# A change to a kernel

A Trainium2 kernel in raw Bass. Each change is traced through the code before it is run; then its result is given, and at the end why.

## The inputs

From the reference program:

~~~python
D_MODEL = 1024
BATCH = 1
SEQ = 256
DEPTH = 2
CHUNK = 64
D_MIX = D_MODEL
CONV_GROUPS = 8
CONV_GROUP_DIM = 64
W_CONV = CONV_GROUPS * CONV_GROUP_DIM
CONV_K = 3
LRU_HEADS = 8
LRU_HEAD_DIM = 64
W_LRU = LRU_HEADS * LRU_HEAD_DIM
LRU_CONV_K = 4
RG_C = 8.0
D_IN_TOT = 3 * W_CONV + 2 * W_LRU
D_FF = 3584
N_EXPERTS = 8
TOP_K = 2
N_DENSE = (DEPTH + 1) // 2
N_MOE = DEPTH // 2
EPS = 1e-6
RMS_EPS = 1e-6
SSD_WIDTH = D_MODEL
SSD_HEAD_DIM = 64
SSD_HEADS = SSD_WIDTH // SSD_HEAD_DIM
SSD_GROUPS = 2
SSD_HEADS_PER_GROUP = SSD_HEADS // SSD_GROUPS
SSD_STATE = 64
SSD_CONV = 4
SSD_CHUNK = 128
SSD_CONV_DIM = SSD_WIDTH + 2 * SSD_GROUPS * SSD_STATE
GLA_HEADS = 8
GLA_VALUE_WIDTH = D_MODEL
GLA_KEY_WIDTH = D_MODEL // 2
GLA_HEAD_K = GLA_KEY_WIDTH // GLA_HEADS
GLA_HEAD_V = GLA_VALUE_WIDTH // GLA_HEADS
GLA_GATE_RANK = 16
GLA_GATE_NORMALIZER = 16.0
GLA_CHUNK = 64
EVEN_IN_WIDTH = sum(EVEN_SPLITS)
EVEN_MIX_WIDTH = SSD_WIDTH + GLA_VALUE_WIDTH
MOBA_HEADS = 16
def setup_inputs(seed=0):
    out = dict(first_inputs(seed))
    for name, value in second_inputs(seed + 1).items():
        if name != "x":
            out[name + "_2"] = value
    return out
def setup_inputs(seed=0):
    import zlib
    import numpy as np
    out = dict(_drawn_inputs(seed))
    spreads = {}
    factors = {'lru_ba': 8.0,
     'lru_bx': 8.0,
     'even_conv_b_2': 4.085,
     'even_ssd_norm_2': 4.984,
     'even_gate_b_2': 3.949,
     'even_gla_norm_2': 7.942,
     'odd_norm_2': 8.0,
     'final_norm_2': 2.727}
    for name, (base, spread) in spreads.items():
        noise = np.random.default_rng([zlib.crc32(name.encode()), seed]).standard_normal(out[name].shape)
        drawn = base * np.exp(spread * noise) if base else spread * noise
        out[name] = jnp.asarray(drawn.astype(out[name].dtype))
    for name, factor in factors.items():
        out[name] = (out[name] * factor).astype(out[name].dtype)
    return out
~~~

## The kernel

This version passes the check below. Parts that the changes do not touch are left out, as marked.

~~~python
from contextlib import ExitStack
import concourse.bass as bass
from concourse import mybir
F32 = mybir.dt.float32
F32R = mybir.dt.float32r
I32 = mybir.dt.int32
ALU = mybir.AluOpType
ACT = mybir.ActivationFunctionType
AX_X = mybir.AxisListType.X
P = 128
D = 1024
S = 256
NT = S // P
KD = D // P
# ... lines 15 to 20 left out
RAW, SPL = 6, 3
UW = 2048
U_LRU0 = 0
U_FFN = U_LRU0 + 14
# ... lines 25 to 29 left out
C_NMIX, C_NFFN, C_CONV, C_LCONV, C_LCB, C_BA, C_BX, C_LAM = 0, 16, 32, 56, 88, 96, 104, 112
C_ENORM, C_ONORM, C_ECONV, C_ECB, C_SSDN, C_GB, C_GLAN = 0, 8, 16, 56, 66, 74, 78
R0, R1 = 120, 79
E_Z, E_XBC, E_DT, E_Q, E_K, E_V, E_LR, E_G = 0, 1024, 2304, 2320, 2832, 3344, 4368, 4384
def build(nc, a, out):
    with ExitStack() as ctx:
# ... lines 36 to 38 left out
        def sem(name):
            if name not in names:
                names[name] = ctx.enter_context(nc.semaphore(name))
            return names[name]
# ... lines 43 to 45 left out
        X = sb("X", [P, NT, D])
        hTf = sb("hTf", [P, KD, S])
        hhi = sb("hhi", [P, 2048], F32R)
        hlo = sb("hlo", [P, 2048], F32R)
        ya = sb("ya", [P, 4096], F32R)
        with nc.sbuf_tensor("gb", [P, 4096], F32) as gb:
            pass
        yb = sb("yb", [P, 4096], F32R)
        A = sb("arena", [P, 10752])
# ... lines 55 to 60 left out
        PT = sb("PT", [P, 2, P])
        m01 = sb("m01", [P, S])
        sm = sb("sm", [P, 256])
        tab = sb("tab", [P, 4], I32)
        ps = ctx.enter_context(nc.psum_tensor("ps", [P, 8, 512], F32))
        def ar(o, *shape):
            n = 1
            for s in shape:
                n *= s
            v = A[:, o:o + n]
            return v if len(shape) == 1 else v.rearrange(
                "p (a b) -> p a b" if len(shape) == 2 else "p (a b c) -> p a b c",
                **dict(zip("abc", shape)))
# ... lines 74 to 79 left out
        H = 8224
        HTOK = ar(H, NT, D)
        ssq, rst, tpow, mhalf = sm[:, 0:16], sm[:, 16:32], sm[:, 32:48], sm[:, 48:64]
        s8 = sm[:, 64:72]
        one_col = ones[:, 0:1]
        UP, UC, GG, CV, CO = ar(0, 4, 259), ar(1040, 4, S), ar(2064, 4, S), ar(3088, 4, 258), ar(4128, 4, S)
        RR, II, TT, YF = ar(5152, 4, S), ar(6176, 4, S), ar(7200, 4, S), ar(H, KD, S)
        GT = ar(0, 4, S)
# ... lines 88 to 97 left out
        w_in, w_out = a["w_in"], a["w_out"]
        ewi, ewo = a["even_w_in_2"][0], a["even_w_out_2"][0]
# ... lines 100 to 106 stand in the diff
        s_const = sem("consts_made")
        s_pt = sem("params_turned")
        s_ptc = sem("params_copied")
        s_par2, s_bd = sem("late_par_loaded"), sem("gate_w_loaded")
        N_PAR, N_PAR2, N_BD = 8, 14, 8
        block = ctx.enter_context(nc.Block())
        @block.sync
        def _(sp):
            def load(u, src):
                c, d = u
                if c >= RAW or not isinstance(d, int):
                    sp.wait_ge(w_lo, plus(c - RAW + 1, 6, d))
                dst = raw[:, c % RAW, :]
                if len(src.shape) == 3:
                    dst = dst.rearrange("p (k n) -> p k n", k=src.shape[1])
                sp.dma_start(dst, src).then_inc(w_loaded[c % RAW], 16)
# ... lines 123 to 131 stand in the diff
            def rows(o, src, pat):
                src = src.rearrange(pat, p=P)
                par(gb[o:o + src.shape[0], 2176:2304], src)
            def gate_weights():
                sp.wait_ge(sem("bd_zero"), 1)
                for l in range(2):
                    for m, w in enumerate((a["lru_wa"], a["lru_wx"])):
                        for r in range(2):
                            dst = gb[64 * r:64 * r + 64, 1024 * l + 512 * m:1024 * l + 512 * (m + 1)]
# ... lines 141 to 156 left out
                par(gb[:, 2112:2176].rearrange("p (k n) -> p k n", k=8), cols(a["w_router"][0], 0, NE, 0, 8))
# ... lines 158 to 166 stand in the diff
            load_group(U_FFN, fg, 0)
            load_group(U_FFN + 2, fu, 0)
            with_down = fd.rearrange("(q k p) n -> q p k n", k=2, p=P)
            with sp.Fori(1, NG) as g:
# ... lines 171 to 230 left out
            def link(ins):
                steps[0] += 1
                ins.then_inc(s_pool, 1)
                pool.wait_ge(s_pool, steps[0])
# ... lines 235 to 252 left out
                pool.wait_ge(sem("ssq_a"), SSQ_A[k])
# ... lines 254 to 264 left out
        def _(act):
            steps = [0]
            s_act = sem("act_step")
            def link(ins):
                steps[0] += 1
                ins.then_inc(s_act, 1)
                act.wait_ge(s_act, steps[0])
            def split(u):
                c, d = u
                if c >= U_END:
                    return
                act.wait_ge(w_loaded[c % RAW], plus(16 * (c // RAW + 1), 16, d))
                if c >= SPL or not isinstance(d, int):
                    act.wait_ge(w_used, plus(c - SPL + 1, 6, d))
                act.activation(hi_of(u), raw[:, c % RAW, :], ACT.Copy).then_inc(w_hi, 1)
            def after(c, d=0, n=1):
                for i in range(n):
                    split((c + i + SPL, d))
            def rows(o, src, pat):
                src = src.rearrange(pat, p=P)
                act.dma_start(A[o:o + src.shape[0], 0:128], src).then_inc(s_par, 16)
# ... lines 286 to 289 left out
            rows(C_LCB, a["lru_conv_b"], "l (c p) -> (l c) p")
# ... lines 291 to 300 stand in the diff
                act.wait_ge(sem("a_pt"), c2 + 1)
                if c2 >= 2:
                    act.wait_ge(sem("a_o"), c2 - 1)
                act.activation(gbv(768 * (c2 % 2), 2, 384), ps[:, 0:2, 0:384], ACT.Copy).then_inc(sem("a_ptc"), 1)
# ... lines 305 to 328 stand in the diff
                after(c0, n=2)
                used(c0 + 1)
                for b in range(2):
                    ins = act.activation(UP[:, 2 * b:2 * b + 2, 3:259], ps[:, b, :].rearrange("p (c t) -> p c t", c=2), ACT.Copy)
                ins.then_inc(sem("lru_ev"), 1)
# ... lines 334 to 342 stand in the diff
                                   bias=PT[:, 0, C_BA + 4 * l + c:C_BA + 4 * l + c + 1]).then_inc(sem("lru_r"), 1)
                act.wait_ge(sem("lru_gate"), 2 * l + 2)
                for c in range(4):
# ... lines 346 to 374 stand in the diff
            def hparts(g):
                act.wait_ge(sem("f_h"), g + 1)
                act.activation(ya[:, 0:1024], HF[:, :, :], ACT.Copy).then_inc(sem("f_hi"), 1)
# ... lines 378 to 382 left out
            with act.Fori(1, NG) as g:
                dd = act.snap(g - 1)
                after(U_FFN + 4, dd, 2)
                used(U_FFN + 5, dd)
                silu(g)
                after(U_FFN + 6, dd, 4)
# ... lines 389 to 399 stand in the diff
            act.activation(ar(256, NT, NE), ar(256, NT, NE), ACT.Exp).then_inc(sem("r_exp"), 1)
            XEh, HTh, Yh = ya[:, 0:1024], ya[:, 2048:2560], yb[:, 0:1024]
            MSG = ar(1024, 512)
            def gath_hi(k):
                act.wait_ge(sem("m_gth"), k + 1)
                act.activation(XEh, ps[:, 5:7, :].rearrange("p b n -> p (b n)"), ACT.Copy).then_inc(sem("m_xhi"), 1)
            def ht_hi(g):
                act.wait_ge(sem("m_tr"), g + 1)
                act.activation(HTh, ps[:, 4, :], ACT.Copy).then_inc(sem("m_hthi"), 1)
# ... lines 409 to 411 left out
            with act.Fori(0, njobs) as j:
# ... lines 413 to 428 left out
                used(U_MOE + 41, dj)
                act.activation(Yh, ps[:, 2:4, :].rearrange("p b n -> p (b n)"), ACT.Copy).then_inc(sem("m_yhi"), 1)
            dn = act.snap(njobs * NG)
# ... lines 432 to 438 stand in the diff
            for n in range(2):
# ... lines 440 to 442 left out
                act.activation(XP[:, 4 * n:4 * n + 4, 3:259], ps[:, 2 * n:2 * n + 2, :].rearrange("p b (c t) -> p (b c) t", c=2),
                               ACT.Copy).then_inc(sem("e_ev"), 1)
# ... lines 445 to 447 left out
            act.activation(XP[:, 8:10, 3:259], ps[:, 0, :].rearrange("p (c t) -> p c t", c=2), ACT.Copy).then_inc(sem("e_ev"), 1)
# ... lines 449 to 460 left out
            for h in range(2):
                act.wait_ge(sem("e_conv"), h + 1)
                lo, hi = ((0, 8), (8, 10))[h]
# ... lines 464 to 467 left out
            for q in range(8):
                act.wait_ge(sem("s_seg"), q + 1)
                mb = ar(9248 + 512 * (q % 2), 512)
                act.activation(mb, mb, ACT.Exp).then_inc(sem("s_exp"), 1)
            act.wait_ge(sem("x_ready"), 6)
            act.activation(ar(5152, 1024), ar(2592, 1024), ACT.Square, accum_out=ssq[:, 0:1]).then_inc(sem("ssq_a"), 1)
# ... lines 474 to 477 left out
            act.activation(Q, ps[:, 2:4, :].rearrange("p b (c t) -> p (b c) t", c=2), ACT.Copy, scale=0.125).then_inc(sem("e_ev"), 1)
            after(c, dn, 2)
            c += 2
            used(c - 1, dn)
# ... lines 482 to 488 stand in the diff
            act.activation(TMP, TMP, ACT.Ln, bias=1.0).then_inc(sem("g_ln"), 1)
# ... lines 490 to 492 left out
            act.activation(Q1, TMP, ACT.Exp, scale=1.0 / 16).then_inc(sem("g_e"), 1)
            act.activation(K1, TMP, ACT.Exp, scale=-1.0 / 16).then_inc(sem("g_e"), 1)
# ... lines 495 to 504 left out
            act.activation(sm[:, 192:208].rearrange("p (a b) -> p a b", b=4),
                           GC.rearrange("p c (n t) -> p c n t", t=64)[:, :, :, 63], ACT.Exp, scale=1.0 / 16).then_inc(sem("g_e"), 1)
            act.wait_ge(sem("g_e"), 4)
            act.activation(GC, GC, ACT.Exp, scale=1.0 / 16).then_inc(sem("g_e"), 1)
            v_group(c + 2, 1)
            c += 4
            for n in range(2):
# ... lines 512 to 515 left out
                if n == 0:
                    act.wait_ge(sem("t_lo"), 10)
# ... lines 518 to 528 stand in the diff
                c += 2
                used(c - 1, dn)
                b = 2 * (n % 2)
                kind, half = n // 2, n % 2
                if kind < 2:
                    ins = act.activation((MQ, MK)[kind][:, 4 * half:4 * half + 4, :],
                                         ps[:, b:b + 2, :].rearrange("p b (c t) -> p (b c) t", c=2), ACT.Copy,
                                         scale=0.125 if kind == 0 else 1.0)
# ... lines 537 to 541 left out
            for c2 in range(8):
                PB = ar(8192 + 768 * (c2 % 2), 2, 384)
                act.wait_ge(sem("a_max"), c2 + 1)
                for r in range(2):
                    for i in range(NT):
                        v = PB[:, r, 0:128] if i == 0 else PB[:, r, 128:384]
                        k = 4 * c2 + 2 * i + r
                        ins = act.activation(v, v, ACT.Exp, bias=gbv(2048, 32)[:, k:k + 1],
                                             accum_out=gbv(2080, 32)[:, k:k + 1])
                ins.then_inc(sem("a_exp"), 1)
# ... lines 552 to 558 stand in the diff
        @block.vector
        def _(dve):
            steps = [0]
            s_dve = sem("dve_step")
            def link(ins):
                steps[0] += 1
                ins.then_inc(s_dve, 1)
                dve.wait_ge(s_dve, steps[0])
            def tt(o, x, y, op):
                return dve.tensor_tensor(o, x, y, op)
            def split(u):
                c, d = u
                if c >= U_END:
                    return
                dve.wait_ge(w_hi, plus(c + 1, 6, d))
                dve.tensor_tensor(lo_of(u), raw[:, c % RAW, :], hi_of(u).bitcast(F32), ALU.subtract).then_inc(w_lo, 1)
            def after(c, d=0, n=1):
                for i in range(n):
                    split((c + i + SPL, d))
            def used(c, d=0):
                dve.wait_ge(w_used, plus(c + 1, 6, d))
            def log1p_half(x, o, t, n):
# ... lines 581 to 586 left out
                for k in (11, 9, 7, 5, 3):
# ... lines 588 to 598 stand in the diff
                dve.tensor_tensor_reduce(junk, src, src, 1.0, 0.0, ALU.mult, ALU.add, ssq[:, 1:2]).then_inc(sem("ssq_v"), 1)
            def normed(k, src):
# ... lines 601 to 621 stand in the diff
                for i in range(NT):
                    for h in range(2):
                        ins = tt(X[:, i, 512 * h:512 * (h + 1)], X[:, i, 512 * h:512 * (h + 1)], ps[:, 4 + 2 * i + h, :], ALU.add)
                ins.then_inc(sem("x_ready"), 1)
                xr[0] += 1
                dve.wait_ge(sem("x_ready"), xr[0])
# ... lines 628 to 630 left out
            def bank2(b):
                return ps[:, b:b + 2, :].rearrange("p b (c t) -> p (b c) t", c=2)
            def lru(l, c0):
# ... lines 634 to 636 left out
                dve.wait_ge(sem("lru_ev"), 3 * l + 1)
# ... lines 638 to 648 left out
                after(c0 + 2, n=2)
                dve.wait_ge(sem("lru_ev"), 3 * l + 2)
# ... lines 651 to 663 stand in the diff
                link(ins)
                for k in range(1, 3):
# ... lines 666 to 693 stand in the diff
            log1p_half(sm[:, 80:88], sm[:, 88:96], TS1, 8)
# ... lines 695 to 709 stand in the diff
                tt(HF, SG, bank2(2), ALU.mult).then_inc(sem("f_h"), 1)
                dve.wait_ge(sem("f_hi"), g + 1)
                tt(ya[:, 1024:2048], HF.rearrange("p c t -> p (c t)"), ya[:, 0:1024].bitcast(F32), ALU.subtract).then_inc(sem("f_lo"), 1)
# ... lines 713 to 720 left out
            after(U_FFN + 40, n=2)
            used(U_FFN + 41)
# ... lines 723 to 733 stand in the diff
            ins.then_inc(sem("htok"), 1)
# ... lines 735 to 863 left out
            dve.memset(ar(2124, 1), 0.0).then_inc(sem("x_ready"), 1)
            xr[0] += 1
            dve.wait_ge(sem("x_ready"), xr[0])
# ... lines 867 to 871 left out
            ins.then_inc(sem("x_ready"), 1)
            xr[0] += 1
            dve.wait_ge(sem("x_ready"), xr[0])
            ssq_of(5, X[:, 1, :], HTOK[:, 1, :])
# ... lines 876 to 882 stand in the diff
                    ins = dve.tensor_scalar(CVV[:, q, :], XP[:, q, 0:S], col(1, C_ECONV + q), col(1, C_ECB + q), ALU.mult, ALU.add)
# ... lines 884 to 973 left out
            tt(ar(2592, 2048), ar(2592, 2048), ar(7200, 2048), ALU.mult).then_inc(sem("x_ready"), 1)
            xr[0] += 1
            dve.wait_ge(sem("x_ready"), xr[0])
            ssq_of(6, Y[:, 1, :], ar(6176, D))
# ... lines 978 to 984 stand in the diff
            SCT = gb[:, 2048:3072]
# ... lines 986 to 1030 left out
            def state(n):
                dve.wait_ge(sem("g_kv"), n)
                kv = ps[:, 0:2, :].rearrange("p b (c v) -> p (b c) v", c=2)
                new = S1[n].rearrange("p (c v) -> p c v", c=4)
# ... lines 1035 to 1059 left out
            dve.tensor_reduce(ssq[:, 0:16], ar(4608, 16, P), AX_X, ALU.add).then_inc(sem("ssq_v"), 1)
            dve.wait_ge(sem("rstd"), 8)
            link(tt(heads(O, 16), heads(O, 16), per_head(rst, 16, P), ALU.mult))
# ... lines 1063 to 1076 stand in the diff
            link(dve.memset(M3, 0.0))
            dve.tensor_scalar(M3[:, 0:P], ustr[:, :], -1e30, None, ALU.mult)
# ... lines 1079 to 1087 left out
            for c2 in range(8):
# ... lines 1089 to 1093 left out
                tt(PB, ps[:, b:b + 2, 0:384], M3.unsqueeze(1).to_broadcast([P, 2, 384]), ALU.add).then_inc(sem("a_sm"), 1)
# ... lines 1095 to 1103 left out
            dve.wait_ge(sem("o_ev"), 8)
# ... lines 1105 to 1111 stand in the diff
            residual()
            ssq_of(9, X[:, 1, :], HTOK[:, 1, :])
            dve.wait_ge(sem("rstd"), 10)
            dve.wait_ge(s_bg, 48)
            for i in range(NT):
                dve.scalar_tensor_tensor(HTOK[:, i, :], X[:, i, :], rst[:, i:i + 1], BG, ALU.mult, ALU.mult).then_inc(sem("res_ready"), 1)
        @block.tensor
        def _(pe):
            def lo_ready(u):
                pe.wait_ge(w_lo, plus(u[0] + 1, 6, u[1]))
            def three(o, xh, xl, wh, wl, first, last, weights_stationary):
# ... lines 1123 to 1126 left out
                for n, (s, m) in enumerate(seq):
                    ins = pe.matmul(o, s, m, start=first and n == 0, stop=last and n == 2, skip_group_check=True)
# ... lines 1129 to 1138 stand in the diff
                            ins = three(ps[:, bank + q // 2, (q % 2) * S:(q % 2 + 1) * S], XH[:, 4 * h + k, :], XL[:, 4 * h + k, :],
                                        wh[:, k, P * q:P * (q + 1)], wl[:, k, P * q:P * (q + 1)],
                                        h == 0 and k == 0 and q % 2 == 0, h == 1 and k == 3, True)
                    ins.then_inc(w_used, 1)
            def group_t(c, bank, d=0):
                for h in range(2):
                    u = (c + h, d)
                    lo_ready(u)
                    wh, wl = (x.rearrange("p (k n) -> p k n", k=4) for x in (hi_of(u), lo_of(u)))
                    for k in range(4):
                        for i in range(NT):
                            t = slice(P * i, P * (i + 1))
                            ins = three(ps[:, bank + i, :], XH[:, 4 * h + k, t], XL[:, 4 * h + k, t], wh[:, k, :], wl[:, k, :],
                                        h == 0 and k == 0, h == 1 and k == 3, False)
                    ins.then_inc(w_used, 1)
            def rows_t(u, yh, yl, first, last):
                lo_ready(u)
                wh, wl = (x.rearrange("p (k n) -> p k n", k=2) for x in (hi_of(u), lo_of(u)))
                for k in range(2):
                    for i in range(NT):
                        t = slice(P * i, P * (i + 1))
                        for h in range(2):
                            n = slice(512 * h, 512 * (h + 1))
                            ins = three(ps[:, 4 + 2 * i + h, :], yh[:, k, t], yl[:, k, t], wh[:, k, n], wl[:, k, n],
                                        first and k == 0, last and k == 1, False)
                ins.then_inc(w_used, 1)
            def ck(x, n=KD):
                return x.rearrange("p (k t) -> p k t", k=n)
            def out_proj(c, d=0, both=False):
                n = 8 if both else 4
                for q in range(n):
                    y = ya if q < 4 else yb
                    k = 2 * (q % 4)
                    rows_t((c + q, d), ck(y[:, 0:2048])[:, k:k + 2, :], ck(y[:, 2048:4096])[:, k:k + 2, :], q == 0, q == n - 1)
            def turn(k, src):
                hr = 2 * k + 2
                pe.wait_ge(sem("h_ready"), hr)
                b = TB[k]
                for c in range(KD):
# ... lines 1178 to 1196 stand in the diff
                for m in range(2):
                    for c in range(4):
                        o = 1024 * l + 512 * m + P * c
# ... lines 1200 to 1225 stand in the diff
                group_f(U_FFN + 4, 0, dd)
                pe.wait_ge(sem("f_h"), g)
                down(U_FFN + 6, dd, g - 1, first, False)
                group_f(U_FFN + 8, 2, dd)
            ffn_step(1, 0, True)
            with pe.Fori(2, NG) as g:
# ... lines 1232 to 1242 stand in the diff
                    ins = pe.matmul(ps[:, 4, NE * i:NE * (i + 1)], hTf[:, k, P * i:P * (i + 1)], WR[:, k, :], start=k == 0, stop=k == KD - 1)
# ... lines 1244 to 1330 left out
                moe_down(U_MOE + 40, dj, dj + (NG - 1), False, True)
# ... lines 1332 to 1342 stand in the diff
            lo_ready(u)
            wh, wl = (x.rearrange("p (k n) -> p k n", k=8) for x in (hi_of(u), lo_of(u)))
            for k in range(KD):
                for q in range(2):
                    ins = three(ps[:, 0, S * q:S * (q + 1)], XH[:, k, :], XL[:, k, :], wh[:, k, P * q:P * (q + 1)],
# ... lines 1348 to 1353 stand in the diff
            ins.then_inc(sem("d_ps"), 1)
            pe.wait_ge(sem("e_ev"), 2)
            group_t(c, 2, dn)
# ... lines 1357 to 1492 left out
            turn(6, ar(0, NT, D))
            parts(6)
# ... lines 1495 to 1505 stand in the diff
                if c2 >= 2:
# ... lines 1507 to 1565 left out
~~~

## The check

Each version is built for the chip and then run in the instruction-level simulator with its race detector on. The run must end, and the outputs must be finite and agree with the reference within bounds. A version can fail by a data race, a semaphore race, a deadlock, NaN or inf, wrong values, a read of memory that it has not written, or a refusal by the build. The simulator fills memory that was never written with NaN and refuses most reads of bytes that still belong to an earlier tile. The race detector takes semaphore waits and drains, with what follows from them, as order. Queue order serves between TensorE's matmuls and transposes, except in the row-tile case below; on another engine it does not order a compute instruction's write after an earlier compute instruction's read, whatever the distance. It also counts as data races, when nothing orders them, two engines on one PSUM bank and 32-partition quadrant, reads included; two matmuls from different row tiles of one tiling mode into one bank and quadrant; and two Pool instructions in which different Q7 cores both read or both write the same 16 partitions, the cores being counted from each operand's start partition. A wait on an engine's compute instruction covers its earlier compute instructions. Most reads of SBUF or PSUM bytes last written under another tensor's name are refused, padding included.

## Change 1, to the kernel above

~~~diff
--- before.py
+++ after.py
@@ -100,7 +100,8 @@
         owi, owo = a["odd_w_in_2"][0], a["odd_w_out_2"][0]
         fg, fu, fd = a["ffn_w_gate"][0], a["ffn_w_up"][0], a["ffn_w_down"][0]
         LRU_ORDER = (3, 4, 0, 2, 1)
-        TB = (0, 0, 0, 0, 0, 4, 0, 0, 0)
+        LRU_ROWS = (2, 3, 0, 1)
+        TB = (0, 0, 0, 0, 4, 4, 0, 0, 0)
         BG = A[:, 5152:6176]
         s_par, s_x, s_out = sem("par_loaded"), sem("x_loaded"), sem("out_stored")
         s_bg = sem("gain_loaded")
@@ -123,9 +124,9 @@
             def load_group(c, m, o, d=0):
                 for h in range(2):
                     load((c + h, d), cols(m, o, GW, 4 * h, 4 * h + 4))
-            def load_rows(c, m, n, d=0):
-                for q in range(n):
-                    load((c + q, d), m[2 * P * q:2 * P * (q + 1), :].rearrange("(k p) n -> p k n", p=P))
+            def load_rows(c, m, n, d=0, order=range(8)):
+                for i, q in enumerate(order[0:n]):
+                    load((c + i, d), m[2 * P * q:2 * P * (q + 1), :].rearrange("(k p) n -> p k n", p=P))
             sp.dma_start(X[:, :, :], a["x"][0].rearrange("(i p) n -> p i n", p=P)).then_inc(s_x, 16)
             def par(dst, src, s=s_par2):
                 sp.dma_start(dst, src).then_inc(s, 16)
@@ -158,9 +159,11 @@
             def lru(l, c):
                 for n, g in enumerate(LRU_ORDER):
                     load_group(c + 2 * n, w_in[l], GW * g)
+                    if l == 0 and n == 0:
+                        sp.wait_ge(s_par, 16 * N_PAR)
                     if l == 0 and n == 2:
                         gate_weights()
-                load_rows(c + 10, w_out[l], 4)
+                load_rows(c + 10, w_out[l], 4, order=LRU_ROWS)
                 if l == 0:
                     late_params()
             lru(0, U_LRU0)
@@ -291,10 +294,9 @@
             rows(C_BA, a["lru_ba"], "l (c p) -> (l c) p")
             rows(C_BX, a["lru_bx"], "l (c p) -> (l c) p")
             rows(C_LAM, a["lru_lambda"], "l (c p) -> (l c) p")
-            for u in range(SPL):
-                split((u, 0))
-            act.wait_ge(sem("lam_abs"), 1)
-            act.activation(sm[:, 80:88], sm[:, 72:80], ACT.Exp, scale=-1.0).then_inc(sem("lam_exp"), 1)
+            act.wait_ge(s_x, 16)
+            act.activation(A[:, 7200:8224], X[:, 0, :], ACT.Square, accum_out=ssq[:, 0:1]).then_inc(sem("ssq_a"), 1)
+            split((0, 0))
             def used(c, d=0):
                 act.wait_ge(w_used, plus(c + 1, 6, d))
             def att_copy(c2):
@@ -305,24 +307,23 @@
             def load_gain(src):
                 act.dma_start(BG, src.partition_broadcast(P)).then_inc(s_bg, 16)
             def norm_ssq(k, src):
-                if k == 0:
-                    act.wait_ge(s_x, 16)
-                else:
-                    act.wait_ge(sem("x_ready"), k)
+                act.wait_ge(sem("x_ready"), k)
                 act.activation(A[:, 7200:8224], src, ACT.Square, accum_out=ssq[:, 0:1]).then_inc(sem("ssq_a"), 1)
-            def turn(k, full, gain, hi, parts=True):
+            def turn(k, gain, hi=None, full=None):
                 b = TB[k]
-                act.wait_ge(sem("turned"), 2 * k + 1)
-                for c in range(4):
-                    ins = act.activation(full[:, c, :], ps[:, b + c // 2, (c % 2) * S:(c % 2 + 1) * S],
-                                         ACT.Copy, scale=gain(c))
-                ins.then_inc(sem("full_a"), 1)
-                if not parts:
-                    return
-                act.wait_ge(sem("full_a"), k + 1)
-                act.activation(hi[:, 0:1024], full[:, 0:4, :], ACT.Copy).then_inc(sem("t_hi"), 1)
-                act.wait_ge(sem("full_v"), k + 1)
-                act.activation(hi[:, 1024:2048], full[:, 4:8, :], ACT.Copy).then_inc(sem("t_hi"), 1)
+                for q in range(4 if hi is not None else 2):
+                    act.wait_ge(sem("turned"), 4 * k + q + 1)
+                    for c in (2 * q, 2 * q + 1):
+                        dst = full[:, c, :] if hi is None else hi[:, S * c:S * (c + 1)]
+                        ins = act.activation(dst, ps[:, b + q, (c % 2) * S:(c % 2 + 1) * S], ACT.Copy, scale=gain(c))
+                    if hi is not None:
+                        ins.then_inc(sem("t_hi"), 1)
+                if hi is None:
+                    ins.then_inc(sem("full_a"), 1)
+                elif full is not None:
+                    for c in range(KD):
+                        ins = act.activation(full[:, c, :], ps[:, b + c // 2, (c % 2) * S:(c % 2 + 1) * S], ACT.Copy, scale=gain(c))
+                    ins.then_inc(sem("full_a"), 1)
             def gcol(t, o):
                 return lambda c: PT[:, t, o + c:o + c + 1]
             def lru(l, c0):
@@ -334,9 +335,6 @@
                 after(c0 + 2, n=2)
                 used(c0 + 3)
                 act.activation(GG[:, :, :], ps[:, 2:4, :].rearrange("p b (c t) -> p (b c) t", c=2), ACT.Copy).then_inc(sem("lru_ev"), 1)
-                after(c0 + 4, n=2)
-                used(c0 + 5)
-                act.activation(CO[:, :, :], ps[:, 0:2, :].rearrange("p b (c t) -> p (b c) t", c=2), ACT.Copy).then_inc(sem("lru_ev"), 1)
                 act.wait_ge(sem("lru_gate"), 2 * l + 1)
                 for c in range(4):
                     act.activation(RR[:, c, :], ps[:, 4 + c // 2, (c % 2) * S:(c % 2 + 1) * S], ACT.Sigmoid,
@@ -346,29 +344,38 @@
                     ins = act.activation(II[:, c, :], ps[:, 6 + c // 2, (c % 2) * S:(c % 2 + 1) * S], ACT.Sigmoid,
                                          bias=PT[:, 0, C_BX + 4 * l + c:C_BX + 4 * l + c + 1])
                 ins.then_inc(sem("lru_i"), 1)
-                after(c0 + 6)
+                act.wait_ge(sem("lru_gt"), l + 1)
+                act.activation(GT[:, :, :], GT[:, :, :], ACT.Sigmoid, scale=1.5957691216057308).then_inc(sem("lru_sg"), 1)
+                after(c0 + 4)
                 act.wait_ge(sem("lru_r"), 4 * l + 4)
                 for c in range(4):
                     ins = act.activation(TT[:, c, :], RR[:, c, :], ACT.Tanh, scale=s8[:, 4 * l + c:4 * l + c + 1])
                 ins.then_inc(sem("lru_th"), 1)
-                act.wait_ge(sem("lru_gt"), l + 1)
-                act.activation(GT[:, :, :], GT[:, :, :], ACT.Sigmoid, scale=1.5957691216057308).then_inc(sem("lru_sg"), 1)
-                after(c0 + 7)
                 act.wait_ge(sem("lru_th"), l + 1)
                 for c in range(4):
                     ins = act.activation(RR[:, c, :], RR[:, c, :], ACT.Exp, scale=s8[:, 4 * l + c:4 * l + c + 1])
                 ins.then_inc(sem("lru_a"), 1)
-                after(c0 + 8, n=2)
+                after(c0 + 5)
+                used(c0 + 5)
+                act.activation(CO[:, :, :], ps[:, 0:2, :].rearrange("p b (c t) -> p (b c) t", c=2), ACT.Copy).then_inc(sem("lru_ev"), 1)
+                after(c0 + 6)
                 act.wait_ge(sem("lru_m"), l + 1)
                 act.activation(TT[:, :, :], TT[:, :, :], ACT.Sqrt, scale=-1.0).then_inc(sem("lru_s"), 1)
-                act.wait_ge(sem("lru_y"), l + 1)
-                act.activation(ya[:, 0:2048], YF[:, :, :], ACT.Copy).then_inc(sem("lru_yhi"), 1)
+                after(c0 + 7)
+                act.wait_ge(sem("lru_y"), 2 * l + 1)
+                act.activation(ya[:, 1024:2048], YF[:, 4:8, :], ACT.Copy).then_inc(sem("lru_yhi"), 1)
+                after(c0 + 8, n=2)
+                act.wait_ge(sem("lru_y"), 2 * l + 2)
+                act.activation(ya[:, 0:1024], YF[:, 0:4, :], ACT.Copy).then_inc(sem("lru_yhi"), 1)
                 after(c0 + 10, n=4)
-            norm_ssq(0, X[:, 0, :])
-            turn(0, hTf, gcol(0, C_NMIX), hhi)
+            turn(0, gcol(0, C_NMIX), hhi)
+            for u in range(1, SPL):
+                split((u, 0))
+            act.wait_ge(sem("lam_abs"), 1)
+            act.activation(sm[:, 80:88], sm[:, 72:80], ACT.Exp, scale=-1.0).then_inc(sem("lam_exp"), 1)
             lru(0, U_LRU0)
             norm_ssq(1, X[:, 0, :])
-            turn(1, hTf, gcol(0, C_NFFN), hhi)
+            turn(1, gcol(0, C_NFFN), hhi)
             SG, HF = ar(0, 4, S), ar(1024, 4, S)
             def silu(g):
                 act.activation(SG[:, :, :], ps[:, 0:2, :].rearrange("p b (c t) -> p (b c) t", c=2), ACT.Silu).then_inc(sem("f_silu"), 1)
@@ -389,11 +396,11 @@
                 hparts(g)
             after(U_FFN + 40, n=2)
             norm_ssq(2, X[:, 0, :])
-            turn(2, hTf, gcol(0, C_NMIX + 8), hhi)
+            turn(2, gcol(0, C_NMIX + 8), hhi)
             lru(1, U_LRU1)
             norm_ssq(3, X[:, 0, :])
             load_gain(a["norm_ffn"][1])
-            turn(3, hTf, gcol(0, C_NFFN + 8), None, parts=False)
+            turn(3, gcol(0, C_NFFN + 8), full=hTf)
             act.wait_ge(sem("htok"), 1)
             act.activation(hhi[:, :], HTOK.rearrange("p i n -> p (i n)"), ACT.Copy).then_inc(sem("htok_hi"), 1)
             act.wait_ge(sem("r_sub"), 1)
@@ -432,7 +439,7 @@
             norm_ssq(4, X[:, 0, :])
             load_gain(a["norm_final"])
             norm_ssq(5, X[:, 0, :])
-            turn(4, hTf, gcol(1, C_ENORM), hhi)
+            turn(4, gcol(1, C_ENORM), hhi, hTf)
             XP, CVV = ar(0, 10, 259), ar(2592, 10, S)
             Z = ar(7200, NT, D)
             c = U_SSD
@@ -482,7 +489,7 @@
             act.activation(K, ps[:, 0:2, :].rearrange("p b (c t) -> p (b c) t", c=2), ACT.Copy).then_inc(sem("e_ev"), 1)
             act.wait_ge(sem("g_lr"), 1)
             act.activation(gb[0:16, 2048:2304], ps[0:16, 2, 0:S], ACT.Copy).then_inc(sem("g_lrc"), 1)
-            turn(5, ar(7200, KD, S), gcol(1, C_SSDN), ya)
+            turn(5, gcol(1, C_SSDN), ya)
             TMP, GC, Q1, K1 = ar(2560, 4, S), ar(3584, 4, S), ar(4608, 4, S), ar(5632, 4, S)
             act.wait_ge(sem("g_abs"), 1)
             link(act.activation(TMP, TMP, ACT.Exp, scale=-1.0))
@@ -518,11 +525,11 @@
                 for i in range(NT):
                     ins = act.activation(SGL[:, i, 512 * n:512 * (n + 1)], ps[:, b + i, :], ACT.Silu)
                 ins.then_inc(sem("e_ev"), 1)
-            turn(6, ar(6656, KD, S), lambda c: PT[:, 1, C_GLAN:C_GLAN + 1], yb)
+            turn(6, lambda c: PT[:, 1, C_GLAN:C_GLAN + 1], yb)
             after(c, dn, 8)
             c += 8
             norm_ssq(7, X[:, 0, :])
-            turn(7, hTf, gcol(1, C_ONORM), hhi)
+            turn(7, gcol(1, C_ONORM), hhi)
             MQ, MK, MV, MZ = ar(0, KD, S), ar(2048, KD, S), ar(4096, NT, D), ar(6144, NT, D)
             for n in range(8):
                 after(c, dn, 2)
@@ -552,7 +559,7 @@
                 if c2 >= 1:
                     att_copy(c2 - 1)
             att_copy(7)
-            turn(8, MQ, lambda c: one_col, ya)
+            turn(8, lambda c: one_col, ya)
             after(c, dn, 4)
             norm_ssq(8, X[:, 0, :])
             load_gain(a["final_norm_2"])
@@ -588,11 +595,6 @@
                     link(dve.scalar_tensor_tensor(o, o, 1.0 / k, w, ALU.add, ALU.mult))
                 link(dve.scalar_tensor_tensor(o, o, 1.0, z, ALU.add, ALU.mult))
             dve.memset(gb[:, 0:2048], 0.0).then_inc(sem("bd_zero"), 1)
-            dve.wait_ge(s_pt, 1)
-            dve.tensor_copy(PT[:, 0, 0:R0], ps[:, 0, 0:R0]).then_inc(s_ptc, 1)
-            dve.wait_ge(s_ptc, 1)
-            LAM = PT[:, 0, C_LAM:C_LAM + 8]
-            dve.scalar_tensor_tensor(sm[:, 72:80], LAM, -1.0, LAM, ALU.mult, ALU.max).then_inc(sem("lam_abs"), 1)
             def ssq_of(k, src, junk):
                 if k == 0:
                     dve.wait_ge(s_x, 16)
@@ -601,21 +603,21 @@
                 dve.wait_ge(sem("rstd"), k + 1)
                 for i in range(NT):
                     dve.tensor_scalar(HTOK[:, i, :], src[:, i, :], rst[:, i:i + 1], None, ALU.mult).then_inc(sem("h_ready"), 1)
-            def turn(k, full, gain, hi, lo, parts=True):
+            def turn(k, gain, hi=None, lo=None, full=None):
                 b = TB[k]
-                dve.wait_ge(sem("turned"), 2 * k + 2)
-                for c in range(4, 8):
-                    ins = dve.tensor_scalar(full[:, c, :], ps[:, b + c // 2, (c % 2) * S:(c % 2 + 1) * S],
-                                            gain(c), None, ALU.mult)
-                ins.then_inc(sem("full_v"), 1)
-                if not parts:
+                if hi is None:
+                    dve.wait_ge(sem("turned"), 4 * k + 4)
+                    for c in range(4, 8):
+                        ins = dve.tensor_scalar(full[:, c, :], ps[:, b + c // 2, (c % 2) * S:(c % 2 + 1) * S], gain(c), None, ALU.mult)
+                    ins.then_inc(sem("full_v"), 1)
                     return
-                dve.wait_ge(sem("full_v"), k + 1)
-                n = 2 * (k - (k > 3))
-                for h in range(2):
-                    dve.wait_ge(sem("t_hi"), n + h + 1)
-                    tt(lo[:, 1024 * h:1024 * (h + 1)], full[:, 4 * h:4 * h + 4, :].rearrange("p c t -> p (c t)"),
-                       hi[:, 1024 * h:1024 * (h + 1)].bitcast(F32), ALU.subtract).then_inc(sem("t_lo"), 1)
+                for c in range(KD):
+                    if c % 2 == 0:
+                        dve.wait_ge(sem("t_hi"), 4 * (k - (k > 3)) + c // 2 + 1)
+                    ins = dve.scalar_tensor_tensor(lo[:, S * c:S * (c + 1)], ps[:, b + c // 2, (c % 2) * S:(c % 2 + 1) * S], gain(c),
+                                                   hi[:, S * c:S * (c + 1)].bitcast(F32), ALU.mult, ALU.subtract)
+                    if c % 4 == 3:
+                        ins.then_inc(sem("t_lo"), 1)
             def gcol(t, o):
                 return lambda c: PT[:, t, o + c:o + c + 1]
             def residual():
@@ -651,13 +653,30 @@
                 link(tt(GT, GG, GG, ALU.mult))
                 link(dve.tensor_scalar(GT, GT, 0.044715, 1.0, ALU.mult, ALU.add))
                 tt(GT, GT, GG, ALU.mult).then_inc(sem("lru_gt"), 1)
-                after(c0 + 4, n=2)
-                after(c0 + 6)
+                after(c0 + 4)
+                dve.wait_ge(sem("lru_i"), l + 1)
+                tt(II, II, UC, ALU.mult)
+                dve.wait_ge(sem("lru_sg"), l + 1)
+                link(tt(GG, GG, GT, ALU.mult))
+                dve.wait_ge(sem("lru_a"), l + 1)
+                link(tt(GT, RR, RR, ALU.mult))
+                dve.scalar_tensor_tensor(TT, GT, 1.0, TT, ALU.add, ALU.mult).then_inc(sem("lru_m"), 1)
+                after(c0 + 5, n=2)
+                dve.wait_ge(sem("lru_s"), l + 1)
+                link(tt(TT, TT, II, ALU.mult))
+                for c in range(4):
+                    ins = dve.tensor_tensor_scan(UC[:, c, :], RR[:, c, :], TT[:, c, :], 0.0, ALU.mult, ALU.add)
+                link(ins)
+                tt(YF[:, 4:8, :], UC, GG, ALU.mult).then_inc(sem("lru_y"), 1)
+                after(c0 + 7)
+                def lo_half(h):
+                    dve.wait_ge(sem("lru_yhi"), 2 * l + 2 - h)
+                    tt(ya[:, 2048 + 1024 * h:3072 + 1024 * h], YF[:, 4 * h:4 * h + 4, :].rearrange("p c t -> p (c t)"),
+                       ya[:, 1024 * h:1024 * (h + 1)].bitcast(F32), ALU.subtract).then_inc(sem("lru_ylo"), 1)
                 used(c0 + 7)
                 dve.wait_ge(sem("lru_ev"), 3 * l + 3)
                 tt(CV[:, :, 2:258], CO, bank2(2), ALU.mult).then_inc(sem("lru_v"), 1)
-                dve.wait_ge(sem("lru_v"), 2 * l + 1)
-                after(c0 + 7)
+                dve.wait_ge(sem("lru_v"), l + 1)
                 w = C_CONV + 12 * l
                 for c in range(4):
                     ins = dve.tensor_scalar(CO[:, c, :], CV[:, c, 0:S], col(0, w + c), None, ALU.mult)
@@ -666,28 +685,24 @@
                     for c in range(4):
                         ins = dve.scalar_tensor_tensor(CO[:, c, :], CV[:, c, k:k + S], col(0, w + 4 * k + c), CO[:, c, :], ALU.mult, ALU.add)
                     link(ins)
-                dve.wait_ge(sem("lru_sg"), l + 1)
-                link(tt(GG, GG, GT, ALU.mult))
-                dve.wait_ge(sem("lru_a"), l + 1)
-                link(tt(GT, RR, RR, ALU.mult))
-                dve.scalar_tensor_tensor(TT, GT, 1.0, TT, ALU.add, ALU.mult).then_inc(sem("lru_m"), 1)
-                dve.wait_ge(sem("lru_i"), l + 1)
-                link(tt(II, II, UC, ALU.mult))
+                lo_half(1)
                 after(c0 + 8, n=2)
                 used(c0 + 9)
-                tt(YF[:, 0:4, :], CO, bank2(0), ALU.mult).then_inc(sem("lru_v"), 1)
-                dve.wait_ge(sem("lru_s"), l + 1)
-                link(tt(TT, TT, II, ALU.mult))
-                for c in range(4):
-                    ins = dve.tensor_tensor_scan(UC[:, c, :], RR[:, c, :], TT[:, c, :], 0.0, ALU.mult, ALU.add)
-                link(ins)
-                tt(YF[:, 4:8, :], UC, GG, ALU.mult).then_inc(sem("lru_y"), 1)
-                dve.wait_ge(sem("lru_yhi"), l + 1)
-                tt(ya[:, 2048:4096], YF.rearrange("p c t -> p (c t)"), ya[:, 0:2048].bitcast(F32), ALU.subtract).then_inc(sem("lru_ylo"), 1)
+                tt(YF[:, 0:4, :], CO, bank2(0), ALU.mult).then_inc(sem("lru_y"), 1)
+                lo_half(0)
                 after(c0 + 10, n=4)
                 used(c0 + 13)
                 residual()
-            for u in range(SPL):
+            ssq_of(0, X[:, 1, :], HTOK[:, 1, :])
+            normed(0, X)
+            split((0, 0))
+            dve.wait_ge(s_pt, 1)
+            dve.tensor_copy(PT[:, 0, 0:R0], ps[:, 0, 0:R0]).then_inc(s_ptc, 1)
+            dve.wait_ge(s_ptc, 1)
+            LAM = PT[:, 0, C_LAM:C_LAM + 8]
+            dve.scalar_tensor_tensor(sm[:, 72:80], LAM, -1.0, LAM, ALU.mult, ALU.max).then_inc(sem("lam_abs"), 1)
+            turn(0, gcol(0, C_NMIX), hhi, hlo)
+            for u in range(1, SPL):
                 split((u, 0))
             dve.wait_ge(sem("lam_exp"), 1)
             TS1 = gb[:, 3840:3904]
@@ -695,15 +710,12 @@
             link(dve.tensor_scalar(sm[:, 96:104], LAM, -1.0, 0.0, ALU.mult, ALU.max))
             link(dve.scalar_tensor_tensor(sm[:, 88:96], sm[:, 88:96], 2.0, sm[:, 96:104], ALU.mult, ALU.add))
             dve.tensor_scalar(s8, sm[:, 88:96], -8.0, None, ALU.mult).then_inc(sem("s8"), 1)
-            ssq_of(0, X[:, 1, :], HTOK[:, 1, :])
-            normed(0, X)
-            turn(0, hTf, gcol(0, C_NMIX), hhi, hlo)
             lru(0, U_LRU0)
             ssq_of(1, X[:, 1, :], HTOK[:, 1, :])
             dve.wait_ge(s_pt, 2)
             dve.tensor_copy(PT[:, 1, 0:R1], ps[:, 0, 0:R1]).then_inc(s_ptc, 1)
             normed(1, X)
-            turn(1, hTf, gcol(0, C_NFFN), hhi, hlo)
+            turn(1, gcol(0, C_NFFN), hhi, hlo)
             SG, HF = ar(0, 4, S), ar(1024, 4, S)
             def hidden(g):
                 dve.wait_ge(sem("f_silu"), g + 1)
@@ -723,11 +735,11 @@
             residual()
             ssq_of(2, X[:, 1, :], HTOK[:, 1, :])
             normed(2, X)
-            turn(2, hTf, gcol(0, C_NMIX + 8), hhi, hlo)
+            turn(2, gcol(0, C_NMIX + 8), hhi, hlo)
             lru(1, U_LRU1)
             ssq_of(3, X[:, 1, :], HTOK[:, 1, :])
             normed(3, X)
-            turn(3, hTf, gcol(0, C_NFFN + 8), None, None, parts=False)
+            turn(3, gcol(0, C_NFFN + 8), full=hTf)
             dve.wait_ge(s_bg, 16)
             for i in range(NT):
                 ins = tt(HTOK[:, i, :], HTOK[:, i, :], BG, ALU.mult)
@@ -876,7 +888,7 @@
             XP, CVV = ar(0, 10, 259), ar(2592, 10, S)
             link(dve.memset(XP[:, :, 0:3], 0.0))
             normed(5, X)
-            turn(4, hTf, gcol(1, C_ENORM), hhi, hlo)
+            turn(4, gcol(1, C_ENORM), hhi, hlo)
             c = U_SSD
             def conv(lo, hi):
                 for q in range(lo, hi):
@@ -978,7 +990,7 @@
             normed(6, Y)
             after(c + 9, dn, 4)
             c += 13
-            turn(5, ar(7200, KD, S), gcol(1, C_SSDN), ya[:, 0:2048], ya[:, 2048:4096])
+            turn(5, gcol(1, C_SSDN), ya[:, 0:2048], ya[:, 2048:4096])
             Q, K = ar(0, 4, S), ar(1024, 4, S)
             TMP, GC, Q1, K1 = ar(2560, 4, S), ar(3584, 4, S), ar(4608, 4, S), ar(5632, 4, S)
             Q4 = ar(6656, 2048)
@@ -1063,14 +1075,14 @@
             dve.wait_ge(sem("e_ev"), 11)
             for i in range(NT):
                 tt(ar(1024 * i, D), ar(1024 * i, D), ar(8704 + 1024 * i, D), ALU.mult).then_inc(sem("h_ready"), 1)
-            turn(6, ar(6656, KD, S), lambda c: PT[:, 1, C_GLAN:C_GLAN + 1], yb[:, 0:2048], yb[:, 2048:4096])
+            turn(6, lambda c: PT[:, 1, C_GLAN:C_GLAN + 1], yb[:, 0:2048], yb[:, 2048:4096])
             after(c, dn, 8)
             c += 8
             used(c - 1, dn)
             residual()
             ssq_of(8, X[:, 1, :], HTOK[:, 1, :])
             normed(8, X)
-            turn(7, hTf, gcol(1, C_ONORM), hhi, hlo)
+            turn(7, gcol(1, C_ONORM), hhi, hlo)
             after(c, dn, 16)
             c += 16
             M3, NM, RS = gb[:, 1600:1984], gb[:, 2048:2080], gb[:, 2080:2112]
@@ -1105,7 +1117,7 @@
             MZ = ar(6144, NT, D)
             for i in range(NT):
                 tt(OT[:, i, :], OT[:, i, :], MZ[:, i, :], ALU.mult).then_inc(sem("h_ready"), 1)
-            turn(8, ar(0, KD, S), lambda c: one_col, ya[:, 0:2048], ya[:, 2048:4096])
+            turn(8, lambda c: one_col, ya[:, 0:2048], ya[:, 2048:4096])
             after(c, dn, 4)
             c += 4
             used(c - 1, dn)
@@ -1129,10 +1141,12 @@
                 return ins
             XH = hhi[:, :].rearrange("p (k t) -> p k t", k=KD)
             XL = hlo[:, :].rearrange("p (k t) -> p k t", k=KD)
-            def group_f(c, bank, d=0):
+            def group_f(c, bank, d=0, new=None):
                 for h in range(2):
                     u = (c + h, d)
                     lo_ready(u)
+                    if h == 1 and new is not None:
+                        parts(new)
                     wh, wl = (x.rearrange("p (k n) -> p k n", k=4) for x in (hi_of(u), lo_of(u)))
                     for k in range(4):
                         for q in range(4):
@@ -1178,19 +1192,17 @@
                     for i in range(NT):
                         o = (c % 2) * S + P * i
                         ins = pe.transpose(ps[:, b + c // 2, o:o + P], src[:, i, P * c:P * (c + 1)], ident[:, :])
-                    if c % 4 == 3:
+                    if c % 2 == 1:
                         ins.then_inc(sem("turned"), 1)
-            def parts(k):
-                pe.wait_ge(sem("t_lo"), 2 * (k - (k > 3)) + 2)
+            def parts(k, half=1):
+                pe.wait_ge(sem("t_lo"), 2 * (k - (k > 3)) + half + 1)
             pe.wait_ge(s_const, 1)
             pe.wait_ge(s_par, 16 * N_PAR)
             pe.transpose(ps[:, 0, 0:R0], A[0:R0, 0:128], ident[0:R0, 0:R0]).then_inc(s_pt, 1)
             pe.wait_ge(s_ptc, 1)
             def lru(l, c0):
-                group_f(c0, 0)
+                group_f(c0, 0, new=2 * l)
                 group_f(c0 + 2, 2)
-                pe.wait_ge(sem("lru_ev"), 3 * l + 1)
-                group_f(c0 + 4, 0)
                 pe.wait_ge(sem("lru_uc"), l + 1)
                 if l == 0:
                     pe.wait_ge(s_bd, 16 * N_BD)
@@ -1200,26 +1212,31 @@
                         ins = pe.matmul(ps[:, 4 + 2 * m + c // 2, (c % 2) * S:(c % 2 + 1) * S], gb[:, o:o + P], UC[:, c, :],
                                         start=True, stop=True)
                     ins.then_inc(sem("lru_gate"), 1)
+                pe.wait_ge(sem("lru_ev"), 3 * l + 1)
+                group_f(c0 + 4, 0)
                 pe.wait_ge(sem("lru_ev"), 3 * l + 2)
                 group_f(c0 + 6, 2)
                 pe.wait_ge(sem("lru_ev"), 3 * l + 3)
                 group_f(c0 + 8, 0)
-                pe.wait_ge(sem("lru_ylo"), l + 1)
-                out_proj(c0 + 10)
+                for n, q in enumerate(LRU_ROWS):
+                    if n % 2 == 0:
+                        pe.wait_ge(sem("lru_ylo"), 2 * l + n // 2 + 1)
+                    k = 2 * q
+                    rows_t((c0 + 10 + n, 0), ck(ya[:, 0:2048])[:, k:k + 2, :], ck(ya[:, 2048:4096])[:, k:k + 2, :], n == 0, n == 3)
             turn(0, HTOK)
-            parts(0)
+            parts(0, 0)
             lru(0, U_LRU0)
             pe.wait_ge(s_par2, 16 * N_PAR2)
             pe.transpose(ps[:, 0, 0:R1], gb[0:R1, 2176:2304], ident[0:R1, 0:R1]).then_inc(s_pt, 1)
             pe.wait_ge(s_ptc, 2)
             turn(1, HTOK)
-            parts(1)
+            parts(1, 0)
             HH, HL = ck(ya[:, 0:1024], 4), ck(ya[:, 1024:2048], 4)
             def down(c, d, g, first, last):
                 pe.wait_ge(sem("f_lo"), g + 1)
                 for q in range(2):
                     rows_t((c + q, d), HH[:, 2 * q:2 * q + 2, :], HL[:, 2 * q:2 * q + 2, :], first and q == 0, last and q == 1)
-            group_f(U_FFN, 0)
+            group_f(U_FFN, 0, new=1)
             group_f(U_FFN + 2, 2)
             def ffn_step(g, dd, first):
                 pe.wait_ge(sem("f_silu"), g)
@@ -1232,11 +1249,11 @@
                 ffn_step(g, pe.snap(g - 1), False)
             down(U_FFN + 40, 0, NG - 1, False, True)
             turn(2, HTOK)
-            parts(2)
+            parts(2, 0)
             lru(1, U_LRU1)
             turn(3, HTOK)
-            pe.wait_ge(sem("full_a"), 4)
-            pe.wait_ge(sem("full_v"), 4)
+            pe.wait_ge(sem("full_a"), 1)
+            pe.wait_ge(sem("full_v"), 1)
             WR = gb[:, 2112:2176].rearrange("p (k n) -> p k n", k=8)
             for i in range(NT):
                 for k in range(KD):
@@ -1332,11 +1349,11 @@
             scatter(njobs)
             dn = pe.snap(njobs * NG)
             turn(4, HTOK)
-            parts(4)
+            parts(4, 0)
             c = U_SSD
             WS = gbv(3072, KD, 32)
             CVV = ar(2592, 10, S)
-            group_f(c, 0, dn)
+            group_f(c, 0, dn, new=4)
             group_f(c + 2, 2, dn)
             pe.wait_ge(sem("e_ev"), 1)
             u = (c + 4, dn)
@@ -1348,6 +1365,7 @@
                                 wl[:, k, P * q:P * (q + 1)], k == 0 and q == 0, k == KD - 1, True)
             ins.then_inc(w_used, 1)
             c += 5
+            pe.wait_ge(sem("full_a"), 2)
             for i in range(NT):
                 for k in range(KD):
                     ins = pe.matmul(ps[:, 4, 16 * i:16 * (i + 1)], hTf[:, k, P * i:P * (i + 1)], WS[:, k, 0:16], start=k == 0, stop=k == KD - 1)
@@ -1495,11 +1513,14 @@
             out_proj(c, dn, both=True)
             c += 8
             turn(7, HTOK)
-            parts(7)
+            parts(7, 0)
             for n in range(8):
                 if n >= 2:
                     pe.wait_ge(sem("o_ev"), n - 1)
-                (group_f if n < 4 else group_t)(c, 2 * (n % 2), dn)
+                if n < 4:
+                    group_f(c, 2 * (n % 2), dn, new=7 if n == 0 else None)
+                else:
+                    group_t(c, 2 * (n % 2), dn)
                 c += 2
             MQ, MK, MV = ar(0, KD, S), ar(2048, KD, S), ar(4096, NT, D)
             def att_scores(c2):
~~~

### Trace

1. The hunks, in order.
- `LRU_ROWS` is added and `TB[4]` goes from 0 to 4.
- `load_rows` takes an order; `sp` waits for `s_par` after the first group.
- ACT's first square moves up, and only unit 0 is split before turn 0.
- ACT `turn` writes `hi` directly from PSUM, one bank per `turned` step, with an optional `full` pass.
- ACT `lru` reorders the CO copy, Tanh, Sigmoid and splits; `lru_y` and `lru_yhi` become two per layer.
- Turn call sites change; turn 3 and turn 4 alone pass `full=hTf`.
- DVE delays the PT copy, computes `lo` from PSUM, and `lru` is reordered with `lo_half`.
- PE: `group_f(new=)`, `turned` four per turn, `parts(k, half)`, gates before group c0+4, rows in `LRU_ROWS` order, `full_a` waits of 1 and 2.

2. Startup: can the new waits lock? ACT issues its parameter DMAs before anything that blocks, so `sp.wait_ge(s_par, 16 * N_PAR)` is met. PE transposes the parameters and then waits for `s_ptc` 1. DVE reaches that copy after `normed(0, X)` and `split((0, 0))`. The latter needs `w_hi` 1, which ACT gives after its square on X. None of these needs PE. The pool body that gives `rstd` is left out apart from its `ssq_a` wait; the matching `ssq_a` increment still comes for norm 0. The square writes A 7200:8224, while the parameter rows are in columns 0:128. This opening runs.

3. Turn 0 counts. PE increments `turned` at c = 1, 3, 5, 7, giving 1..4. ACT with q=0 waits for 1 and reads bank 0 while PE fills bank 1; q=3 waits for 4. `t_hi` reaches 1..4. DVE at c=0 waits for 1, at c=6 for 4, and each bank is read by DVE only after ACT's `hi` read of it. `t_lo` rises at c=3 and c=7. For k=4, `4 * (k - (k > 3))` is 12, and turns 0, 1, 2 made exactly 12 `t_hi`. The counts agree.

4. Operands of the new `lo`: `scalar_tensor_tensor` has one PSUM tensor, one SBUF tensor (`hi`) and a pointer scalar. The Trainium skill's PSUM page allows VectorE one PSUM tensor input, so this is legal. The result is PSUM·gain − hi, the same value as before.

5. Does the early start of `group_f(c0, 0, new=2 * l)` overwrite unread banks? `parts(0, 0)` waits for `t_lo` 1, after chunks 0..3, which occupy banks 0 and 1. The group writes banks 0 and 1. At h=1, `parts(new)` waits for the second half before chunks 4..7 are used, and banks 2 and 3 are written only by the next group. The wait sits where it is needed.

6. LRU, layer 0, unit flow with c0=0. After `after(c0 + 2, n=2)` units 5 and 6 are split. ACT `after(4)` makes hi 7 once unit 4 is used; PE reaches units 4 and 5 after the gates and `lru_ev` 1. ACT then makes hi 8 and CO (`lru_ev` 3), then hi 9 before waiting for `lru_m`. hi 9 needs unit 6 used, which needs lo 6; lo 7 comes from DVE `after(4)`. DVE gives `lru_m` before its lo 8 and lo 9. hi 10 needs unit 7 used, available. DVE gives `lru_y` 1 before lo 10. ACT gives `lru_yhi` 1, then hi 11 and hi 12 need units 8 and 9 used; PE has `lru_ev` 3 and lo 8, lo 9. DVE lo 11 and 12 follow, then `lru_y` 2. No cycle.

7. LRU hazards. `tt(II, II, UC)` has no link of its own, but the following `link(tt(GG, GG, GT))` covers it before the scan overwrites UC. The gate matmuls have read UC before `lru_i`. `lru_v` is now once per layer, matching `l + 1`. CO is read by the CV multiply and rewritten after the `lru_v` wait. Bank 0 is rewritten by group 8 only after `lru_ev` 3, and DVE reads it after `used(c0+9)`.

8. Row order: `LRU_ROWS` is (2, 3, 0, 1). Rows 2 and 3 use chunks 4..7, which are YF[4:8]; `lo_half(1)` waits for `lru_yhi` 2l+1, ACT's write of ya 1024:2048, and comes first. PE waits for `lru_ylo` 2l+1 and then 2l+2. `load_rows` places weight block 2 in unit c+10. Start is at n=0 and stop at n=3. The values match the old sum.

9. Turn 3: `hi` is None, so ACT does q=0, 1 (banks 0, 1) and one `full_a`; DVE waits for `turned` 16 and reads banks 2 and 3, one `full_v`. PE waits for 1 and 1. `full_a` was not incremented by turns 0..2, so the new constants hold.

10. Turn 4 has both `hhi` and `hTf`, b=4. ACT waits for `turned` 17..20 and copies banks 4, 5, 6, 7 to `hhi`, with `t_hi` 13..16. Next comes `elif full is not None: for c in range(KD)`, reading `ps[:, b + c // 2, ...]`, banks 4..7 again. Meanwhile DVE, after `t_hi` 13, reads bank 4 for lo chunks 0 and 1, and after `t_hi` 16 reads bank 7 for chunks 6 and 7.

11. Is ACT's second pass ordered against those DVE reads? `t_hi` orders only ACT's first pass before DVE. ACT would need a wait on `t_lo` 8 or the like before the `full` loop. The printed branch has no wait at all: the last one is `act.wait_ge(sem("turned"), 4 * k + q + 1)` with q=3, satisfied by PE. DVE has no wait on `full_a` either. So ACT's c=6 read of bank 7 and DVE's c=6 read of bank 7 are unordered, all 128 partitions, and likewise in banks 4, 5 and 6. The Trainium skill's PSUM page says that two engines on one bank and quadrant collide even when both only read.

12. Do later waits help? PE's `full_a` 2 orders the dt matmul into bank 4 after ACT's pass, and `parts(4)` inside `group_f` orders it after DVE. Both lie downstream of the pair and give no order between ACT and DVE.

13. Turns 5 to 8 pass no `full`, so the pattern is confined to turn 4. Turn 7's first group waits half by half as turn 0 does. Turns 5, 6 and 8 consume `t_lo` 10, 12 and 16, and ACT's `t_lo` 10 wait agrees with turn 5 being index 4. Some PE waits there are left out.

14. Weighing: the startup, LRU order, counts and values hold on the printed lines, so no deadlock is expected before turn 4. The one fault found is the `full=hTf` pass of turn 4, where ScalarE rereads banks 4..7 while VectorE reads them for `lo`, with no semaphore between on any schedule. The forecast is a PSUM bank conflict reported as a data race.

Verdict before the run: it fails with a data race (chance of passing: 7 in 100).

### Result

The version failed with a data race.

~~~text
PsumBankConflict: PSUM bank conflict (core 0): Activation READ(ps) and the earlier DVE READ(ps) both use PSUM bank 4, partitions 0-31, and nothing orders them: the earlier instruction is DVE instruction #884 and engine Activation is only synchronized with DVE instructions through #882.
Prior Instruction I-2361 : DVE TensorScalarPtr out=[dt.float32r@hlo_set+256:[[2048, 128], [1, 256]]] in=[dt.float32@ps_set+2304:[[4096, 128], [1, 256]], dt.float32@PT_set+129:[[256, 128], [1, 1]], dt.float32@hhi_set+256:[[2048, 128], [1, 256]]] op0=AluOpType.mult reverse0=False op1=AluOpType.subtract reverse1=False apply_transpose=False is_tensor_scalar_addr=False is_scalar_tensor_tensor=True is_tensor_tensor_scan=False negate_second_output=False 
Current Instruction I-1195 : ACT Activation out=[dt.float32@hTf_set:[[2048, 128], [1, 256]]] in=[dt.float32@ps_set+2048:[[4096, 128], [1, 256]], 0, dt.float32@PT_set+128:[[256, 128], [1, 1]], 0] func=ActivationFunctionType.Copy 
~~~

## Trying a fix

Step 11 found it: DVE #884 is turn 4's `lo` for c=1 (ps+2304), ACT's read is `full` for c=0 (ps+2048), both bank 4, and ACT is synchronized only through #882. ACT needs turn 4's second `t_lo`, count 8, before the `full` loop; turn 4 alone takes this branch.

~~~diff
--- before.py
+++ after.py
@@ -322,4 +322,5 @@
                     ins.then_inc(sem("full_a"), 1)
                 elif full is not None:
+                    act.wait_ge(sem("t_lo"), 2 * (k - (k > 3)) + 2)
                     for c in range(KD):
                         ins = act.activation(full[:, c, :], ps[:, b + c // 2, (c % 2) * S:(c % 2 + 1) * S], ACT.Copy, scale=gain(c))
~~~

At k=4 the wait is for 8, raised by DVE's c=7 pass, so all its reads of banks 4 to 7 precede the reread. No cycle arises: ACT has raised `t_hi` to 16 before waiting, and DVE's pass needs nothing else. PE still takes `full_a` 2 before writing bank 4. The remaining risk is a fault in turns 5 to 8, which this stop may have hidden behind left-out lines. Chance of passing: 85 in 100.

The patched version passed the check.

The run confirms that waiting for `t_lo` 8 orders the reread after VectorE's reads, and that nothing after turn 4 fails the check; the patched version was not run on a chip. It cures the fault and keeps the whole change. It gives up some overlap: `t_lo` 7 already frees banks 4 and 5, so c = 0 to 3 could run beside VectorE's chunks 4 to 7. No other printed turn takes this branch.

## Why change 1 failed

The rule comes from the check's description: two engines on one PSUM bank and 32-partition quadrant count as a data race, reads included, unless something orders them. Before the change the old `turn` gave ScalarE chunks 0 to 3 and VectorE chunks 4 to 7, so their banks were disjoint, and `lo` was computed from SBUF.

The skill's PSUM page measures such a pair of reads as `PSUM_COLLISION` with wrong data, so a chip would be harmed whenever they coincide.

The trace in hindsight. The forecast was right, and by the real cause. Step 11 decided it, and it holds. It spelled out bank 7 and added banks 4, 5 and 6; the message reports bank 4. The wait it asked for, `t_lo` 8, is the one in the patched version.

Step 2 rested on the left-out pool body for `rstd`, and step 13 left some PE waits unseen. The patched version leaves the startup, LRU order and counts of steps 2 to 9 as they were and passes, which settles those doubts for the simulator.

To carry over. When a change makes two engines access one PSUM bank and 32-partition quadrant, for example by giving one a second read pass, check that waits order each such pair of accesses, in either direction, since two reads also collide.
